# A change to a kernel

A Trainium2 kernel in raw Bass. Each change is traced through the code before it is run; then its result is given, and at the end why.

## The inputs

From the reference program:

~~~python
D_MODEL = 1024
BATCH = 1
SEQ = 256
DEPTH = 1
DEC_BATCH = 8
DEC_SEQ = 4
PAST_LEN = 256
PAGE_SIZE = 128
HEAD_DIM = 64
DSA_GROUPS = ((128, 1), (512, 4), (2048, 16))
DSA_HEADS = 4
DSA_BLOCK = 128
MOBA_HEADS = 4
MOBA_BLOCK = 256
MOBA_TOPK = 3
MOBA_Q_CHUNK = 64
ROT_DIM = HEAD_DIM // 4
ROPE_THETA = 500000.0
D_FF = -(-8 * D_MODEL // (3 * 256)) * 256
N_DSA_GROUPS = len(DSA_GROUPS)
DSA_WIDTH = N_DSA_GROUPS * DSA_HEADS * HEAD_DIM
DSA_OUT = DSA_HEADS * HEAD_DIM
MOBA_WIDTH = MOBA_HEADS * HEAD_DIM
W_IN_SPLITS = [DSA_WIDTH, 2 * DSA_WIDTH, 3 * DSA_WIDTH, 3 * DSA_WIDTH + MOBA_WIDTH,
               3 * DSA_WIDTH + 2 * MOBA_WIDTH, 3 * DSA_WIDTH + 3 * MOBA_WIDTH,
               3 * DSA_WIDTH + 3 * MOBA_WIDTH + D_MODEL]
W_IN_COLS = 3 * DSA_WIDTH + 3 * MOBA_WIDTH + 2 * D_MODEL
LN_EPS = 1e-5
ALPHA = (2 * DEPTH) ** 0.25
BETA = (8 * DEPTH) ** -0.25
kernel_name = "dilated_moba_gated_deepnorm_decoder_step"
_drawn_inputs = setup_inputs
def setup_inputs(seed: int = 0) -> dict:
    key = jax.random.key(seed)
    ks = jax.random.split(key, 24)
    f32 = jnp.float32
    nrm = lambda k, shape, s: jax.random.normal(k, shape, f32) * s
    n_pages = PAST_LEN // PAGE_SIZE
    n_used = DEC_BATCH * n_pages
    n_phys = n_used + max(1, n_used // 4)
    page_table = jax.random.permutation(ks[0], n_phys)[:n_used].reshape(DEC_BATCH, n_pages).astype(jnp.int32)
    lw = [min(w, PAST_LEN) for w, _ in DSA_GROUPS]
    return {
        'x_prompt': nrm(ks[1], (BATCH, SEQ, D_MODEL), 1.0),
        'x_sample': nrm(ks[2], (DEC_BATCH, DEC_SEQ, D_MODEL), 1.0),
        'cache_kv_a0': nrm(ks[3], (DEPTH, DEC_BATCH, lw[0], 2, DSA_HEADS, HEAD_DIM), 1.0),
        'cache_kv_a1': nrm(ks[4], (DEPTH, DEC_BATCH, lw[1], 2, DSA_HEADS, HEAD_DIM), 1.0),
        'cache_kv_a2': nrm(ks[5], (DEPTH, DEC_BATCH, lw[2], 2, DSA_HEADS, HEAD_DIM), 1.0),
        'cache_kv_b': nrm(ks[6], (DEPTH, n_phys, PAGE_SIZE, 2, MOBA_HEADS, HEAD_DIM), 1.0),
        'page_table': page_table,
        'c_prompt': nrm(ks[7], (BATCH, D_MODEL), 1.0),
        'c_sample': nrm(ks[8], (DEC_BATCH, D_MODEL), 1.0),
        'w_ada': nrm(ks[9], (DEPTH, D_MODEL, 6 * D_MODEL), 0.5 * D_MODEL ** -0.5),
        'b_ada': nrm(ks[10], (DEPTH, 6 * D_MODEL), 0.02),
        'w_in': nrm(ks[11], (DEPTH, D_MODEL, W_IN_COLS), D_MODEL ** -0.5),
        'w_pa': nrm(ks[12], (DEPTH, DSA_OUT, D_MODEL), DSA_OUT ** -0.5),
        'w_pb': nrm(ks[13], (DEPTH, MOBA_WIDTH, D_MODEL), MOBA_WIDTH ** -0.5),
        'w_o': nrm(ks[14], (DEPTH, D_MODEL, D_MODEL), BETA * D_MODEL ** -0.5),
        'ln1_g': 1.0 + nrm(ks[15], (DEPTH, D_MODEL), 0.02),
        'ln1_b': nrm(ks[16], (DEPTH, D_MODEL), 0.02),
        'w_up': nrm(ks[17], (DEPTH, D_MODEL, 2 * D_FF), D_MODEL ** -0.5),
        'w_down': nrm(ks[18], (DEPTH, D_FF, D_MODEL), BETA * D_FF ** -0.5),
        'ln2_g': 1.0 + nrm(ks[19], (DEPTH, D_MODEL), 0.02),
        'ln2_b': nrm(ks[20], (DEPTH, D_MODEL), 0.02),
    }
def setup_inputs(seed=0):
    import zlib
    import numpy as np
    out = dict(_drawn_inputs(seed))
    spreads = {}
    factors = {'cache_kv_b': 6.395, 'ln1_g': 7.707, 'ln1_b': 7.771, 'ln2_g': 8.014, 'ln2_b': 8.339}
    for name, (base, spread) in spreads.items():
        noise = np.random.default_rng([zlib.crc32(name.encode()), seed]).standard_normal(out[name].shape)
        drawn = base * np.exp(spread * noise) if base else spread * noise
        out[name] = __import__('jax').numpy.asarray(drawn.astype(out[name].dtype))
    for name, factor in factors.items():
        out[name] = (out[name] * factor).astype(out[name].dtype)
    return out
~~~

## The kernel

This version passes the check below. Parts that the changes do not touch are left out, as marked.

~~~python
import math
from contextlib import ExitStack
import concourse.bass as bass
from concourse import mybir
from concourse.alu_op_type import AluOpType as ALU
F32 = mybir.dt.float32
F32R = mybir.dt.float32r
ACT = mybir.ActivationFunctionType
D = 1024
KT = D // 128
PROMPT = 256
DEC_B, DEC_T = 8, 4
SAMPLE = DEC_B * DEC_T
# ... lines 14 to 17 left out
E = 64
ROT = E // 4
THETA = 500000.0
D_FF = -(-8 * D // (3 * 256)) * 256
FT = D_FF // 128
# ... lines 23 to 27 left out
SCALE = E ** -0.5
# ... lines 29 to 42 left out
def ropetables():
# ... lines 44 to 49 left out
    for base in (0, E):
# ... lines 51 to 55 left out
def prompt_mask(tile, group):
    import numpy as np
    q = tile * 128 + np.arange(128)[:, None]
    k = np.arange((tile + 1) * 128)[None, :]
    off = q - k
    ok = off >= 0
    if group < 3:
        ok = ok & (off <= WIN[group]) & (off % DIL[group] == 0)
    return np.where(ok, 0.0, NEG).astype(np.float32)
def row_of(r):
    return r // 32 + 4 * (r % 32 // 16), r % 16 // 4, r % 4
def sample_mask():
    import numpy as np
    b, _, t = row_of(np.arange(128))
    m = np.full((128, 832), NEG, np.float32)
    new_b, new_t = np.arange(SAMPLE) // DEC_T, np.arange(SAMPLE) % DEC_T
    def put(at, ok):
        m[:, at:at + ok.shape[1]] = np.where(ok, 0.0, NEG)
    put(0, np.arange(128)[None, :] >= t[:, None])
    put(160, np.arange(256)[None, :] % 4 == t[:, None])
    put(448, np.arange(64)[None, :] % 4 == t[:, None])
    put(544, np.ones((128, 256), bool))
    own = new_b[None, :] == b[:, None]
    put(128, own & (new_t[None, :] <= t[:, None]))
    put(416, own & (new_t[None, :] == t[:, None]))
    put(512, own & (new_t[None, :] == t[:, None]))
    put(800, own & (new_t[None, :] <= t[:, None]))
    return m
C_ID, C_ONE, C_ADA = 0, 128, 256
C_COS = C_ADA + 16
C_SIN = C_COS + TOK
C_MS = C_SIN + TOK
C_MA1 = C_MS + 832
C_MA0 = C_MA1 + 768
C_MB1 = C_MA0 + 384
C_MB0 = C_MB1 + 256
C_EPS = C_MB0 + 128
C_SELM = C_EPS + 1
C_SEL = C_SELM + 8
C_END = C_SEL + SAMPLE
def constants():
    import numpy as np
    c = np.zeros((128, C_END), np.float32)
    c[:, C_ID:C_ID + 128] = np.eye(128)
    c[:, C_ONE:C_ONE + 128] = 1.0 / D
    c[:, C_ADA:C_ADA + 9] = (np.arange(128) % 32)[:, None] == np.arange(9)[None, :]
    c[:, C_COS:C_COS + TOK], c[:, C_SIN:C_SIN + TOK] = ropetables()
    c[:, C_MS:C_MS + 832] = sample_mask()
    for g in range(3):
        c[:, C_MA1 + 256 * g:C_MA1 + 256 * (g + 1)] = prompt_mask(1, g)
        c[:, C_MA0 + 128 * g:C_MA0 + 128 * (g + 1)] = prompt_mask(0, g)
    c[:, C_MB1:C_MB1 + 256] = prompt_mask(1, 3)
    c[:, C_MB0:C_MB0 + 128] = prompt_mask(0, 3)
    c[:, C_EPS] = EPS
    b, h, t = row_of(np.arange(128))
    c[:, C_SELM:C_SELM + 8] = (b // 4 * 4 + h)[:, None] == np.arange(8)[None, :]
    c[:, C_SEL:C_SEL + SAMPLE] = (b * DEC_T + t)[:, None] == np.arange(SAMPLE)[None, :]
    return c
S_PIECES = [(0, 128), (160, 128), (288, 128), (448, 64), (544, 128), (672, 128), (128, 32), (416, 32), (512, 32), (800, 32)]
KEY_COLS = [(0, 128, 2, 0), (128, 256, 2, 160), (384, 64, 3, 0), (448, 256, 3, 96)]
NEW_AT = [(2, 128), (2, 416), (3, 64), (3, 352)]
V_PLACE = [(0, 2), (1, 2), (4, 0), (5, 0), (6, 0), (0, 3), (1, 3), (4, 1)]
SWAP = [(i + ROT // 2) % ROT if i < ROT else i for i in range(32)]
KV_LOADS = 3 + N_PAGES
KV_PLACES = 7
N_POOL_STORES = 8
def block_at(t, blk):
    if isinstance(blk, int):
        return t[:, blk, :]
    return t[:, bass.ds(blk, 1), :].rearrange("p a t -> p (a t)")
ADA_FIRST = (0, 4, 1, 5, 2, 6, 3, 7)
def ada_chunk(n):
    if n < MIX0:
        return ADA_FIRST[n]
    if n < GATE0:
        return N_ADA0 + (n - MIX0) // 2 if (n - MIX0) % 2 else None
    if ADA1 <= n < WO0:
        return 20 + n - ADA1
    if ADA2 <= n < ADA2 + 2:
# ... lines 135 to 143 left out
MIX_N = 12
ROPED = (0, 1, 2, 3, 4, 5, 9, 10)
class Count:
    def __init__(self, sem):
        self.sem, self.n = sem, 0
    def up(self, ins):
        ins.then_inc(self.sem, 1)
        self.n = self.n + 1
def q_blk(g, hp):
    return 2 * g + hp if g < 3 else 18 + hp
def k_blk(g, hp):
    return 6 + 2 * g + hp if g < 3 else 20 + hp
def v_blk(g, hp):
    return 12 + 2 * g + hp if g < 3 else 22 + hp
def gate_slot(g):
    return ([12, 13, 14, 15, 24, 25, 26, 27, 28, 29, 30, 31, 16, 17, 22, 23])[g]
GATES_EARLY = 3
UNITS = [(0, t, (h,)) for t in (1, 0) for h in range(4)] + [(1, t, (h, h + 1)) for t in (1, 0) for h in (0, 2)]
N_UNITS = len(UNITS)
def rows_before(u):
    return sum(len(heads) for _, _, heads in UNITS[:u])
def keys_of(u):
    br, t, _ = UNITS[u]
# ... lines 167 to 172 stand in the diff
    ctx = ExitStack()
    base = nc.sbuf_base if isinstance(nc.sbuf_base, int) else 0
    at = [(base + 63) // 64 * 64]
    def sb(name, shape, dt=F32, offset=None):
        size = 4
        for n in shape[1:]:
            size *= n
        if offset is None:
            offset = at[0]
            at[0] += (size + 31) // 32 * 32
        return nc.alloc_sbuf_tensor_at(name, list(shape), dt, offset=offset), offset
    xT, _ = sb("xT", [128, KT, TOK])
    act_hi, _ = sb("act_hi", [128, KT, TOK], F32R)
    act_lo, _ = sb("act_lo", [128, KT, TOK], F32R)
    raw, _ = sb("raw", [128, RAW, 2048])
    w_hi, _ = sb("w_hi", [128, SPLIT, 1024], F32R)
    w_lo, _ = sb("w_lo", [128, SPLIT, 1024], F32R)
    cst, _ = sb("cst", [128, C_END])
    qkvg, o_qkvg = sb("qkvg", [128, 32, TOK])
    kvin, _ = sb("kvin", [128, 2, 6, 256])
    kT, o_kT = sb("kT", [128, 1664])
    qz, o_qz = sb("qz", [128, 4, 2, 4, 48])
    tok, o_tok = sb("tok", [128, 3, 2, 1024])
    tmp, o_tmp = sb("tmp", [128, 3840])
    o_tokens, o_otok = sb("o_tokens", [128, 2, 2, 256])
    q_rows, _ = sb("q_rows", [128, 4, 2, 128], F32, o_otok)
    mod, _ = sb("mod", [128, 48, 9])
    rowbuf, _ = sb("rowbuf", [128, 3, 256])
    mod_t, _ = sb("mod_t", [128, 8, 9])
    c_z, _ = sb("c_z", [128, KT, 32])
    small, _ = sb("small", [128, 128])
    rows, _ = sb("rows", [64, 128])
    pages, _ = sb("pages", [1, DEC_B * N_PAGES], mybir.dt.int32)
    x_tok, _ = sb("x_tok", [128, 3, D], F32, o_tok)
    s_msk, _ = sb("s_msk", [128, 832], F32, o_tmp)
    s_prb, _ = sb("s_prb", [128, 832], F32, o_tmp + 832 * 4)
    s_prbT, _ = sb("s_prbT", [128, 10, 128], F32, o_qz)
    kc_a, _ = sb("kc_a", [128, 2, 704], F32, o_kT)
    kc_b, _ = sb("kc_b", [128, 2, 704], F32, o_tmp)
    newk, _ = sb("newk", [128, 2, 4, SAMPLE], F32, o_kT + 2 * 704 * 4)
    assert 2 * 704 + 2 * 4 * SAMPLE <= 1664
    msk, _ = sb("msk", [128, 768], F32, o_tmp)
    prb, _ = sb("prb", [128, 2, 768], F32, o_tmp + 768 * 4)
    prbT, _ = sb("prbT", [128, 2, 768], F32, o_tmp + 3 * 768 * 4)
    oT_hi, _ = sb("oT_hi", [128, 4, TOK], F32R, o_kT)
    oT_lo, _ = sb("oT_lo", [128, 4, TOK], F32R, o_qz)
    assert 4 * TOK <= 2 * 832 and 4 * TOK <= 4 * 2 * 4 * 48
    f_hi, _ = sb("f_hi", [128, FT, TOK], F32R, o_qkvg)
    f_lo, _ = sb("f_lo", [128, FT, TOK], F32R, o_qkvg + FT * TOK * 4)
    assert o_qkvg + 2 * FT * TOK * 4 <= o_tok
    ln_rows, _ = sb("ln_rows", [128, 2, D], F32, o_tok)
    y_tok, _ = sb("y_tok", [128, 3, D], F32, o_tok + 2 * D * 4)
    silu_t, _ = sb("silu_t", [128, 2, TOK], F32, o_tmp)
    f_t, _ = sb("f_t", [128, 2, TOK], F32, o_tmp + 2 * TOK * 4)
    rstd, _ = sb("rstd", [128, TOK], F32, o_tmp + 4 * TOK * 4)
    h_t, _ = sb("h_t", [128, 2, TOK], F32, o_tmp + 5 * TOK * 4)
    k_early, _ = sb("k_early", [128, 6, 256], F32, o_qkvg + 24 * TOK * 4)
    k_late, _ = sb("k_late", [128, 6, 256], F32, o_tmp + 3 * 768 * 4)
    v_more, _ = sb("v_more", [128, 6, 256], F32, o_kT)
    o_masked, _ = sb("o_masked", [128, 2, 512], F32, o_qkvg + 8 * TOK * 4)
    gated, _ = sb("gated", [128, 4, TOK], F32, o_tmp)
    shift, _ = sb("shift", [128, TOK], F32, o_tmp)
    off_mean, _ = sb("off_mean", [128, TOK], F32, o_tmp + TOK * 4)
    off_sq, _ = sb("off_sq", [128, TOK], F32, o_tmp + 2 * TOK * 4)
    h2_t, _ = sb("h2_t", [128, KT, TOK], F32, o_qkvg + 16 * TOK * 4)
    rope_t, _ = sb("rope_t", [128, 2, TOK], F32, o_tmp)
    ctok, _ = sb("ctok", [9, D], F32, o_tmp)
    lnp, _ = sb("lnp", [128, 80])
    st6, _ = sb("st6", [128, 3, 4, 6])
# ... lines 242 to 244 left out
    psum = nc.alloc_psum_tensor("psum", [128, 8, 512], F32)
    def sem(name):
        return nc.alloc_semaphore(name)
# ... lines 248 to 257 left out
    x_ready_act, x_ready_dve = sem("x_ready_act"), sem("x_ready_dve")
    rows_ready = sem("rows_ready")
    ada_row, ada_turned, ada_mod = sem("ada_row"), sem("ada_turned"), sem("ada_mod")
    h_ready, h_hi, h_lo = sem("h_ready"), sem("h_hi"), sem("h_lo")
    evicted, sin_done, cos_done, roped = sem("evicted"), sem("sin_done"), sem("cos_done"), sem("roped")
    x_scaled = sem("x_scaled")
    qz_zero, qz_ready = sem("qz_zero"), sem("qz_ready")
    tok_turned, v_tok, k_tok = sem("tok_turned"), sem("v_tok"), sem("k_tok")
    kt_turned, kt_x, kt_y, scored_s = sem("kt_turned"), sem("kt_x"), sem("kt_y"), sem("scored_s")
    max_s, exp_s, prob_s = sem("max_s"), sem("exp_s"), sem("prob_s")
    probT_turned, probT_s, pv_s = sem("probT_turned"), sem("probT_s"), sem("pv_s")
    scored, maxed, exped, turned, prbT_a, prbT_b, pv_done, o_ready = (sem(n) for n in (
        "scored", "maxed", "exped", "turned", "prbT_a", "prbT_b", "pv_done", "o_ready"))
    oT_turned, oT_h, oT_l = sem("oT_turned"), sem("oT_h"), sem("oT_l")
    gate_ready = sem("gate_ready")
    pab_done, gated_ready, merged, merged_hi, merged_lo = (sem(n) for n in (
        "pab_done", "gated_ready", "merged", "merged_hi", "merged_lo"))
    z_ready, shift_done, shift_ready, shifted, squared = (sem(n) for n in (
        "z_ready", "shift_done", "shift_ready", "shifted", "squared"))
    sums_done, off_ready, var_ready, std_ready, rstd_ready = (sem(n) for n in (
        "sums_done", "off_ready", "var_ready", "std_ready", "rstd_ready"))
    centred = sem("centred")
    centred_s, h2s_ready, pool_step, x1_scaled = (sem(n) for n in ("centred_s", "h2s_ready", "pool_step", "x1_scaled"))
    x1_ready, h2_ready, h2_hi, h2_lo = (sem(n) for n in ("x1_ready", "h2_ready", "h2_hi", "h2_lo"))
    silu_ready, f_ready, f_hi_ready, f_lo_ready = sem("silu_ready"), sem("f_ready"), sem("f_hi_ready"), sem("f_lo_ready")
    down_done, z2_ready, z2_turned = sem("down_done"), sem("z2_ready"), sem("z2_turned")
    masks_in, new_keys = sem("masks_in"), sem("new_keys")
    z2_kept, y_scaled, y_gained, y_done_pool = sem("z2_kept"), sem("y_scaled"), sem("y_gained"), sem("y_done_pool")
    var2, std2, rs2, y_norm, y_done = sem("var2"), sem("std2"), sem("rs2"), sem("y_norm"), sem("y_done")
    dve_link = Count(sem("dve_link"))
    sp_past = sem("sp_past")
    def raw_need(n, slot):
        extra = sum(1 for m in (PAB0, PAB0 + 1) if m % RAW == slot and n >= m)
        return 16 * (n // RAW + 1 + extra)
    UP_PAIRS = 3
    UP_TRIPS = PAIRS // UP_PAIRS
    w_in_v = w_in.rearrange("(k p) n -> p k n", p=128)
    w_ada_v = w_ada.rearrange("(k p) n -> p k n", p=128)
    w_o_v = w_o.rearrange("(k p) n -> p k n", p=128)
    w_up_v = w_up.rearrange("(k p) n -> p k n", p=128)
    w_pa_v = w_pa.rearrange("(k p) n -> p k n", p=128)
    w_pb_v = w_pb.rearrange("(k p) n -> p k n", p=128)
    w_down_v = w_down.rearrange("(k p) n -> p k n", p=128)
    def raw8(slot):
        return raw[:, slot, :].rearrange("p (k n) -> p k n", k=8)
    def raw_half(n_static_slot, hh, by_rows):
        if by_rows:
            return raw[:, n_static_slot, 1024 * hh:1024 * hh + 1024]
        return raw8(n_static_slot)[:, :, 128 * hh:128 * hh + 128]
    def kv_place(b, kind):
        return (b % 4, b // 4) if kind == 0 else V_PLACE[b]
    def kv_tiles(b, kind, tile, n=1):
        place, _ = kv_place(b, kind)
        if place < 5:
# ... lines 312 to 324 left out
    def split_hi(act, nb, slot4, rslot, hh, need, by_rows=False):
# ... lines 326 to 331 left out
        nc.scalar.activation(part(w_hi, slot4, by_rows), raw_half(rslot, hh, by_rows), ACT.Copy).then_inc(hi_ready, 1)
# ... lines 333 to 365 left out
    def _(sp):
# ... lines 367 to 369 left out
        def free_slot(n):
# ... lines 371 to 373 left out
            elif m >= 0:
                sp.wait_ge(lo_ready, FIRST_HALF[m + 1])
        def load(n, slot, src, dst):
            free_slot(n)
            sp.dma_start(dst, src).then_inc(raw_in[slot], 16)
# ... lines 379 to 394 left out
        def load_kv(b, kind):
# ... lines 396 to 398 left out
            src = cache_a[2][b, :, kind, :].rearrange("(g r) c -> g r c", r=16)[:, 0:4, :]
            sp.dma_start(kv_tiles(b, kind, 5)[0:64, 0, :], src).then_inc(s, 16)
# ... lines 401 to 404 left out
        def load_static(n):
            if ada_chunk(n) is not None:
                load_ada(n)
            elif n < PAB0:
                col = 3072 + 256 * (n - GATE0)
                load(n, n % RAW, w_in_v[:, :, col:col + 256], raw8(n % RAW))
            elif n < WO0:
# ... lines 412 to 415 left out
            elif n < UP_FIRST:
# ... lines 417 to 422 left out
        for n in range(MIX0, GATE0):
# ... lines 424 to 430 left out
            elif ada_chunk(n) is None:
# ... lines 432 to 474 left out
        for n in range(DOWN0, DOWN0 + 12):
            c, hcol = (n - DOWN0) % 6, (n - DOWN0) // 6
            nk = min(4, FT - 4 * c)
            dst = raw[:, n % RAW, 0:512 * nk].rearrange("p (k n) -> p k n", k=nk)
            load(n, n % RAW, w_down_v[:, 4 * c:4 * c + nk, 512 * hcol:512 * hcol + 512], dst)
        def store_prompt(t, c0, done):
            sp.wait_ge(done, t + 1)
            sp.dma_start(y_prompt[0, 128 * t:128 * t + 128, c0:c0 + 512], y_tok[:, t, c0:c0 + 512]).then_inc(y_stored, 16)
# ... lines 483 to 492 left out
    def mm3(out, hi_l, lo_l, hi_r, lo_r, start, stop):
        nc.tensor.matmul(out, hi_l, hi_r, start=start, stop=False, skip_group_check=True)
        nc.tensor.matmul(out, hi_l, lo_r, start=False, stop=False, skip_group_check=True)
        return nc.tensor.matmul(out, lo_l, hi_r, start=False, stop=stop, skip_group_check=True)
    def unit_mm(pe, nb, slot, bank, rhs_ready=None, before=0):
# ... lines 498 to 506 left out
    def ada_mm(pe, n):
        i, slot, bank = N_ADA_BEFORE[n], n % RAW, ada_bank(N_ADA_BEFORE[n])
# ... lines 509 to 511 left out
        for k in range(KT):
            q = 32 * (k % 4)
            mm = nc.tensor.matmul(psum[q:q + 32, bank, 0:256], c_z[:, k, :], raw8(slot)[:, k, :], start=(k < 4), stop=(k >= 4),
                                  skip_group_check=True)
        mm.then_inc(ada_used, 1)
    def ada_turn(pe, i):
        pe.wait_ge(ada_row, i + 1)
        for hh in range(2):
            mm = nc.tensor.matmul(psum[:, ada_bank(i), 256 + 9 * hh:256 + 9 * hh + 9], rowbuf[:, i % 3, 128 * hh:128 * hh + 128],
                                  cst[:, C_ADA:C_ADA + 9], start=True, stop=True, skip_group_check=True)
# ... lines 522 to 525 left out
    def _(pe):
# ... lines 527 to 563 left out
        for j in range(8):
# ... lines 565 to 568 left out
            for kind in range(2):
# ... lines 570 to 574 left out
                else:
                    pe.wait_ge(roped, k_blk(g, hp) + 1 if g < 3 else 15 + hp)
                    if j >= 2:
                        pe.wait_ge(k_tok, j - 1)
                blk = (v_blk if kind == 0 else k_blk)(g, hp)
                for t in range(2):
                    nc.tensor.transpose(psum[:, bank, 128 * t:128 * t + 128], qkvg[:, blk, 128 * t:128 * t + 128], ident)
                nc.tensor.transpose(psum[0:SAMPLE, bank, 256:384], qkvg[:, blk, PROMPT:TOK], ident).then_inc(tok_turned, 1)
# ... lines 583 to 585 left out
        def keys_turn(i):
# ... lines 587 to 594 left out
            for n, (tile, nr, _) in enumerate(kv_pieces()):
# ... lines 596 to 600 left out
        def sample_scores(quad):
# ... lines 602 to 606 left out
            for g, (c0, n, bank, o0) in enumerate(KEY_COLS):
                for q in range(4):
                    mm = nc.tensor.matmul(psum[32 * q:32 * q + 32, bank, o0:o0 + n], qz[:, g, hp, q, 16 * half:16 * half + 32],
                                          keys_at(q)[:, c0:c0 + n], start=(quad == 0 and g in (0, 2)), stop=(quad == 3),
                                          skip_group_check=True)
            mm.then_inc(scored_s, 1)
        def new_scores():
            pe.wait_ge(new_keys, 24)
            for g, (bank, o0) in enumerate(NEW_AT):
                for hp in range(2):
                    nc.tensor.matmul(psum[:, bank, o0:o0 + SAMPLE], q_rows[:, g, hp, :], newk[:, hp, g, :], start=False, stop=(hp == 1),
                                     skip_group_check=True)
        def gate(g):
            pe.wait_ge(acc_free[g % 2], 12 + g // 2)
            unit_mm(pe, H_GATE + g, g % SPLIT, g % 2)
        for i in range(6):
            keys_turn(i)
        sample_scores(0)
        keys_turn(6)
        keys_turn(7)
        gate(0)
        sample_scores(1)
        gate(1)
        keys_turn(8)
        keys_turn(9)
        gate(2)
        for i in range(10, 14):
            keys_turn(i)
        sample_scores(2)
        keys_turn(14)
        keys_turn(15)
        new_scores()
        sample_scores(3)
# ... lines 640 to 646 stand in the diff
        def sample_values(half):
            if half == 1:
                pe.wait_ge(masked_s, 1)
            for g in range(4):
                nc.tensor.matmul(psum[:, 7, 256 * (g // 3):256 * (g // 3) + 256], s_prbT[0:SAMPLE, 6 + g, :],
                                 tok[0:SAMPLE, 2, 1, 256 * g:256 * g + 256], start=(g == 0), stop=False,
                                 skip_group_check=True)
            for q in range(4):
                place, before = kv_place(4 * half + q, 1)
                pe.wait_ge(kv_in[place], 16 * KV_LOADS * (before + 1))
            for n, (tile, nr, br) in enumerate(((0, 128, 0), (1, 128, 0), (2, 128, 0), (5, 64, 0), (3, 128, 1), (4, 128, 1))):
                for q in range(4):
                    mm = nc.tensor.matmul(psum[32 * q:32 * q + 32, 7, 256 * br:256 * br + 256],
# ... lines 660 to 678 stand in the diff
            if u == 0:
                pe.wait_ge(probT_s, 2)
            else:
# ... lines 682 to 688 stand in the diff
            br, t, heads = UNITS[u]
            pe.wait_ge(prbT_a, u + 1)
            pe.wait_ge(prbT_b, min(u + 1, 4))
            if u >= 1:
                pe.wait_ge(o_ready, u)
            groups, n = (0, 1, 2) if br == 0 else (3,), 0
            for i, h in enumerate(heads):
                for g in groups:
                    for kb in range(t + 1):
                        mm = nc.tensor.matmul(psum[:, 6, E * i:E * i + E], prbT[:, u % 2, 128 * n:128 * n + 128],
                                              tok[:, kb, 1, 256 * g + E * h:256 * g + E * h + E],
                                              start=(g == groups[0] and kb == 0), stop=(g == groups[-1] and kb == t),
                                              skip_group_check=True)
                        n += 1
            mm.then_inc(pv_done, 1)
        def outputs_turn(br):
            for f in range(2):
                for t in range(2):
                    mm = nc.tensor.transpose(psum[:, 3 - br, 256 * f + 128 * t:256 * f + 128 * t + 128],
                                             o_tokens[:, t, br, 128 * f:128 * f + 128], ident)
            mm.then_inc(oT_turned, 1)
        for s in range(1, 16):
            if s + 2 < 16:
# ... lines 712 to 721 stand in the diff
                prompt_values(s - 4)
            if s in (8, 13):
                sample_values(s // 13)
            if s == 14:
                pe.wait_ge(o_ready, 8)
                pe.wait_ge(maxed, 16)
                outputs_turn(0)
        pe.wait_ge(masked_s, 2)
        for f in range(4):
            for half in range(2):
                mm = nc.tensor.matmul(psum[:, 7, SAMPLE * f:SAMPLE * f + SAMPLE], o_masked[:, half, 128 * f:128 * f + 128],
                                      cst[:, C_SEL:C_SEL + SAMPLE], start=(f == 0 and half == 0), stop=(half == 1),
                                      skip_group_check=True)
        mm.then_inc(sel_done, 1)
        ada_mm(pe, ADA1)
        pe.wait_ge(o_ready, N_UNITS)
        outputs_turn(1)
        ada_mm(pe, ADA1 + 1)
        ada_turn(pe, 20)
        for h in range(4):
            nb = H_PAB + h
            pe.wait_ge(lo_ready, nb + 1)
            if h == 0:
# ... lines 745 to 761 left out
        def ones_mm(bank, src, m, first, last):
            return nc.tensor.matmul(psum[:, bank, 0:TOK], ones, src[:, m, :], start=first, stop=last)
        def sums(n):
# ... lines 765 to 767 left out
            mm = ones_mm(6, qkvg[:, 8:16, :], m, n == 0, n == KT - 1)
# ... lines 769 to 809 left out
        def up_pair(j, second=False):
            for q in range(4):
# ... lines 812 to 814 left out
                elif q < 2:
# ... lines 816 to 836 left out
        def down_mm(hcol, kk, m):
# ... lines 838 to 845 left out
            elif kk == FT - 2:
# ... lines 847 to 869 left out
    def _(act):
# ... lines 871 to 873 left out
        def ada_rows(i):
            act.wait_ge(ada_used, i + 1)
            nc.scalar.activation(rowbuf[:, i % 3, :], psum[:, ada_bank(i), 0:256], ACT.Copy).then_inc(ada_row, 1)
        def h_leading(k):
            act.wait_ge(h_ready, k + 1)
            nc.scalar.activation(act_hi[:, k, :], qkvg[:, k, :], ACT.Copy).then_inc(h_hi, 1)
        for i in range(N_ADA0):
            ada_rows(i)
            if i == 4:
                for j in range(2):
                    act.wait_ge(turned_x, j + 1)
                    nc.scalar.activation(xT[:, 4 * j:4 * j + 4, 0:128], psum[:, 1 + j, :].rearrange("p (k c) -> p k c", c=128),
                                         ACT.Copy).then_inc(x_ready_act, 1)
# ... lines 887 to 894 left out
        for c in range(MIX_N):
            for hh in range(2):
# ... lines 897 to 899 left out
                if c in ROPED:
                    act.wait_ge(half_used, nb + 1)
                    nc.scalar.activation(qkvg[:, 2 * c + hh, :], psum[:, hh, 0:TOK], ACT.Copy).then_inc(evicted, 1)
# ... lines 903 to 906 left out
        for j in range(8):
            act.wait_ge(tok_turned, 2 * j + 1)
            bank = 2 * (1 - j % 2)
            nc.scalar.activation(tok[:, 0:2, 1, 128 * j:128 * j + 128],
                                 psum[:, bank, 0:256].rearrange("p (t c) -> p t c", t=2), ACT.Copy)
            nc.scalar.activation(tok[0:SAMPLE, 2, 1, 128 * j:128 * j + 128], psum[0:SAMPLE, bank, 256:384],
                                 ACT.Copy).then_inc(v_tok, 1)
        def gate_copy(g):
# ... lines 915 to 917 left out
            nc.scalar.activation(qkvg[:, gate_slot(g), :], psum[:, g % 2, 0:TOK], ACT.Copy).then_inc(acc_free[g % 2], 1)
        for i in range(16):
# ... lines 920 to 922 left out
            nc.scalar.activation(keys_at(i % 4)[:, 0:384], psum[:, 4 + 2 * (i % 2), 0:384], ACT.Copy).then_inc(kt_x, 1)
            if i in (5, 7):
                hi_static(act, H_GATE + i // 2)
            if i in (7, 9):
                gate_copy(i - 7)
            if i == 7:
                gate_copy(1)
            if i in (11, 13):
                hi_static(act, H_GATE + (i - 3) // 2)
        for br, (c0, c1) in enumerate(((0, 544), (544, 832))):
            act.wait_ge(max_s, br + 1)
            nc.scalar.activation(s_prb[:, c0:c1], s_msk[:, c0:c1], ACT.Exp, bias=small[:, 4 + br:5 + br], scale=SCALE,
                                 accum_out=small[:, 6 + br:7 + br]).then_inc(exp_s, 1)
        def softmax_exp(u):
            if u >= 2:
                act.wait_ge(turned, u - 1)
            if u == 0:
                act.wait_ge(probT_turned, 3)
            for i in range(len(UNITS[u][2])):
                r, n = rows_before(u) + i, keys_of(u)
                act.wait_ge(maxed, r + 1)
                nc.scalar.activation(prb[:, u % 2, i * n:i * n + n], msk[:, i * n:i * n + n], ACT.Exp,
                                     bias=small[:, 16 + r:17 + r], scale=SCALE, accum_out=small[:, 32 + r:33 + r]).then_inc(exped, 1)
        def prbT_copy(u):
            act.wait_ge(turned, u + 1)
# ... lines 948 to 954 stand in the diff
        for s in range(1, 16):
            if s + 2 < 16:
                gate_copy(s + 2)
                hi_static(act, H_GATE + s + 2 + AHEAD)
            if s == 2:
# ... lines 960 to 966 stand in the diff
            if 2 <= s < N_UNITS + 2:
                softmax_exp(s - 2)
            if 3 <= s < N_UNITS + 3:
                prbT_copy(s - 3)
            if s == 14:
                act.wait_ge(acc_free[0], 20)
                act.wait_ge(acc_free[1], 20)
                sigmoids(12, 16)
                sigmoids(28, 32)
            if s == 15:
                sigmoids(24, 28)
                sigmoids(16, 18)
                sigmoids(22, 24)
        def oT_leading(br):
            act.wait_ge(oT_turned, br + 1)
            nc.scalar.activation(oT_hi[:, 2 * br:2 * br + 2, 0:PROMPT], psum[:, 3 - br, :].rearrange("p (k c) -> p k c", c=PROMPT),
                                 ACT.Copy).then_inc(oT_h, 1)
        oT_leading(0)
        act.wait_ge(sel_done, 1)
        nc.scalar.activation(oT_hi[:, :, PROMPT:TOK], psum[:, 7, 0:4 * SAMPLE].rearrange("p (k c) -> p k c", c=SAMPLE),
                             ACT.Copy).then_inc(oT_h, 1)
        ada_rows(20)
        oT_leading(1)
        ada_rows(21)
        for h in range(4):
            hi_static(act, H_PAB + h + AHEAD)
            if h % 2 == 1:
                for m in range(2 * h - 2, 2 * h + 2):
                    act.wait_ge(merged, m + 1)
                    nc.scalar.activation(act_hi[:, m, :], qkvg[:, m, :], ACT.Copy).then_inc(merged_hi, 1)
        def square(m, ready, value):
            act.wait_ge(ready, value)
            nc.scalar.activation(qkvg[:, 8 + m, :], xT[:, m, :], ACT.Square).then_inc(squared, 1)
        for m in range(KT):
            if m < AHEAD:
                hi_static(act, H_WO + m + AHEAD)
            if m == SHIFT_BLOCKS:
                act.wait_ge(shift_done, 1)
                nc.scalar.activation(shift[:], psum[:, 2, 0:TOK], ACT.Copy, scale=float(KT // SHIFT_BLOCKS)).then_inc(shift_ready, 1)
# ... lines 1006 to 1019 left out
        nc.scalar.activation(small[:, 70:71], cst[:, C_EPS:C_EPS + 1], ACT.Sqrt)
        act.wait_ge(sums_done, 1)
        nc.scalar.activation(off_sq[:], psum[:, 3, 0:TOK], ACT.Square).then_inc(off_ready, 1)
        nc.scalar.activation(off_mean[:], psum[:, 3, 0:TOK], ACT.Copy).then_inc(off_ready, 1)
        act.wait_ge(var_ready, 1)
        nc.scalar.activation(rstd[:], off_sq[:], ACT.Sqrt, bias=cst[:, C_EPS:C_EPS + 1]).then_inc(std_ready, 1)
# ... lines 1026 to 1031 left out
        def h2_sample_leading(part_n, k0, k1):
            act.wait_ge(h2s_ready, part_n)
            nc.scalar.activation(act_hi[:, k0:k1, PROMPT:TOK], h2_t[:, k0:k1, PROMPT:TOK], ACT.Copy).then_inc(h2_hi, 1)
# ... lines 1035 to 1041 left out
        def up_pair(j, k, i):
            for q in range(4):
# ... lines 1044 to 1054 left out
                if q >= 2:
                    fi = j * 2 + (q - 2)
                    act.wait_ge(f_ready, fi + 1)
                    nc.scalar.activation(block_at(f_hi, fi), f_t[:, q - 2, :], ACT.Copy).then_inc(f_hi_ready, 1)
# ... lines 1059 to 1073 left out
        for t in range(3):
            nt = 128 if t < 2 else SAMPLE
            act.wait_ge(z2_turned, 10 + t)
            nc.scalar.activation(y_tok[0:nt, t, 0:512], psum[0:nt, t, :], ACT.Copy).then_inc(z2_kept, 1)
        nc.scalar.activation(small[:, 70:71], cst[:, C_EPS:C_EPS + 1], ACT.Sqrt)
        for t in range(3):
            nt = 128 if t < 2 else SAMPLE
            act.wait_ge(var2, t + 1)
            nc.scalar.activation(small[0:nt, 60 + t:61 + t], small[0:nt, 51 + 2 * t:52 + 2 * t], ACT.Sqrt,
                                 bias=cst[0:nt, C_EPS:C_EPS + 1]).then_inc(std2, 1)
# ... lines 1084 to 1088 left out
    def _(dve):
        V = nc.vector
# ... lines 1091 to 1104 left out
        def modulate_samples(dst, src, k, sh, sc):
            by_b = lambda i: mod[:, 8 * i + k:8 * i + k + 2, 1:9].unsqueeze(3).broadcast_to([128, 2, DEC_B, DEC_T])
            d4 = dst[:, k:k + 2, PROMPT:TOK].rearrange("p k (b t) -> p k b t", t=DEC_T)
            s4 = src[:, k:k + 2, PROMPT:TOK].rearrange("p k (b t) -> p k b t", t=DEC_T)
            link(V.tensor_tensor(d4, s4, by_b(sc), ALU.mult))
            link(V.tensor_tensor(d4, d4, by_b(sh), ALU.add))
        def modulate_prompt(dst, src, m, sh, sc, done):
            V.tensor_scalar(dst[:, m, 0:PROMPT], src[:, m, 0:PROMPT], mod[:, 8 * sc + m, 0:1], mod[:, 8 * sh + m, 0:1],
                            ALU.mult, ALU.add).then_inc(done, 1)
        def rest_of(src, m, leading, done):
            dve.wait_ge(leading, m + 1)
            V.tensor_tensor(act_lo[:, m, :], src[:, m, :], act_hi[:, m, :].bitcast(F32), ALU.subtract).then_inc(done, 1)
        def modulate_pair(p):
            dve.wait_ge(ada_mod, 2 * p + 2)
            modulate_samples(qkvg, xT, 2 * p, 0, 1)
            modulate_prompt(qkvg, xT, 2 * p, 0, 1, h_ready)
            modulate_prompt(qkvg, xT, 2 * p + 1, 0, 1, h_ready)
        for i in range(N_ADA0):
# ... lines 1123 to 1136 left out
            if i == 6:
                for k in range(6):
                    rest_of(qkvg, k, h_hi, h_lo)
        modulate_pair(3)
        lo_static(dve, H_MIX)
        rest_of(qkvg, 6, h_hi, h_lo)
        rest_of(qkvg, 7, h_hi, h_lo)
# ... lines 1144 to 1150 left out
        def rope_last(blk, ru, hh):
            dve.wait_ge(sin_done, ru + 1)
            dve.wait_ge(cos_done, ru + 1)
            V.tensor_tensor(block_at(qkvg, blk), block_at(qkvg, blk), rope_t[:, hh, :], ALU.add).then_inc(roped, 1)
        def queries_by_row(g):
            for hp in range(2):
                for h2 in range(2):
                    dst = qz[E * h2:E * h2 + E, g, hp, :, :].rearrange("p q (s c) -> p q s c", c=16)
                    dst = dst[:, :, 0:3:2, 8 * hp + 4 * h2:8 * hp + 4 * h2 + 4]
                    src = qkvg[E * h2:E * h2 + E, q_blk(g, hp), PROMPT:TOK].rearrange("p (s q t) -> p q s t", s=2, t=4)
                    ins = V.tensor_copy(dst, src)
            ins.then_inc(qz_ready, 1)
        dve.wait_ge(tables_in, 16)
        for c in range(MIX_N):
            ru = 2 * ROPED.index(c) if c in ROPED else None
            for hh in range(2):
# ... lines 1167 to 1169 left out
                else:
                    dve.wait_ge(half_used, nb + 1)
                    V.tensor_copy(qkvg[:, 2 * c + hh, :], psum[:, hh, 0:TOK]).then_inc(acc_free[hh], 1)
# ... lines 1173 to 1193 left out
        dve.wait_ge(masks_in, 16)
        for i in range(16):
            dve.wait_ge(kt_turned, i + 1)
            if i >= 4:
                dve.wait_ge(scored_s, i // 4)
            V.tensor_copy(keys_at(i % 4)[:, 384:704], psum[:, 5 + 2 * (i % 2), 0:320]).then_inc(kt_y, 1)
            if i in (5, 7):
                lo_static(dve, H_GATE + i // 2)
            if i in (11, 13):
                lo_static(dve, H_GATE + (i - 3) // 2)
            if i == 9:
                dve.wait_ge(ada_mod, N_ADA0 + MIX_N)
                gain, bias = (lnp[:, c:c + 8].unsqueeze(2).broadcast_to([128, 8, 9]) for c in (48, 56))
                link(V.tensor_tensor(mod_t[:, :, :], mod[:, 32:40, :], bias, ALU.mult))
                link(V.tensor_tensor(mod[:, 24:32, :], mod[:, 24:32, :], mod_t[:, :, :], ALU.add))
                link(V.tensor_tensor(mod[:, 32:40, :], mod[:, 32:40, :], gain, ALU.mult))
        dve.wait_ge(scored_s, 4)
        for j, (c0, c1, bank, o0) in enumerate(((0, 448, 2, 0), (448, 544, 3, 0), (544, 832, 3, 96))):
            ins = V.tensor_tensor_reduce(s_msk[:, c0:c1], psum[:, bank, o0:o0 + c1 - c0], cst[:, C_MS + c0:C_MS + c1],
                                         1.0, -3.0e38, ALU.add, ALU.max, small[:, j:j + 1])
            link(ins)
        link(V.tensor_tensor(small[:, 1:2], small[:, 0:1], small[:, 1:2], ALU.max))
        V.tensor_scalar(small[:, 4:5], small[:, 1:2], -SCALE, None, ALU.mult).then_inc(max_s, 1)
# ... lines 1217 to 1223 stand in the diff
                dve.wait_ge(exped, rows_before(u))
# ... lines 1225 to 1231 stand in the diff
        def prbT_copy(u):
            n = cols_of(u)
            if n > 512:
# ... lines 1235 to 1241 stand in the diff
            dve.wait_ge(exped, r1)
            link(V.reciprocal(small[:, 96 + r0:96 + r1], small[:, 32 + r0:32 + r1]))
            dve.wait_ge(pv_done, u + 1)
            for i, h in enumerate(heads):
                ins = V.tensor_scalar(o_tokens[:, t, br, E * h:E * h + E], psum[:, 6, E * i:E * i + E],
                                      small[:, 96 + r0 + i:97 + r0 + i], None, ALU.mult)
            ins.then_inc(o_ready, 1)
# ... lines 1249 to 1255 stand in the diff
                                      psum[:, 7, 256 * br:256 * br + 256].rearrange("p (j e) -> p j e", e=E), pick, ALU.mult)
            ins.then_inc(masked_s, 1)
        def oT_rest(br):
            dve.wait_ge(oT_h, 1 if br == 0 else 3)
            V.tensor_tensor(oT_lo[:, 2 * br:2 * br + 2, 0:PROMPT], psum[:, 3 - br, :].rearrange("p (k c) -> p k c", c=PROMPT),
                            oT_hi[:, 2 * br:2 * br + 2, 0:PROMPT].bitcast(F32), ALU.subtract).then_inc(oT_l, 1)
        for s in range(1, 16):
            if s == 1:
                dve.wait_ge(exp_s, 2)
                link(V.reciprocal(small[:, 10:12], small[:, 6:8]))
                for br, (c0, c1) in enumerate(((0, 544), (544, 832))):
                    V.tensor_scalar(s_prb[:, c0:c1], s_prb[:, c0:c1], small[:, 10 + br:11 + br], None, ALU.mult).then_inc(prob_s, 1)
                lo_static(dve, H_GATE + 6)
            if s + 2 < 16:
                lo_static(dve, H_GATE + s + 2 + AHEAD)
            if 2 <= s < N_UNITS + 2:
                softmax_max(s - 2)
            if 3 <= s < N_UNITS + 3:
                prbT_copy(s - 3)
            if s >= 4:
                out_copy(s - 4)
            if s == 9:
                own_rows(0)
# ... lines 1279 to 1286 left out
        def merged_rest(m):
            dve.wait_ge(merged_hi, m + 1)
            V.tensor_tensor(act_lo[:, m, :], qkvg[:, m, :], act_hi[:, m, :].bitcast(F32), ALU.subtract).then_inc(merged_lo, 1)
        for h in range(4):
            dve.wait_ge(gate_ready, (1, 2, 3, 5)[h])
            for m in range(4):
# ... lines 1293 to 1299 left out
                gate = qkvg[:, gate_slot(blk + 8 * (h % 2)), :]
                dst = gated[:, m, :] if h % 2 else qkvg[:, blk, :]
# ... lines 1302 to 1403 left out
        def piece(t, q):
            nt = 128 if t < 2 else SAMPLE
            src = y_tok[0:nt, t, 256 * q:256 * q + 256] if q < 2 else psum[0:nt, t + 3 * (q - 2), 0:256]
            dve_link.up(V.bn_stats(st6[0:nt, t, q, :], src))
# ... lines 1408 to 1442 left out
        def biased(t, c0, scaled):
            nt = 128 if t < 2 else SAMPLE
            dve.wait_ge(y_scaled, scaled)
            V.scalar_tensor_tensor(y_tok[0:nt, t, c0:D], y_tok[0:nt, t, c0:D], small[0:nt, 63 + t:64 + t],
                                   ln_rows[0:nt, 1, c0:D], ALU.mult, ALU.add).then_inc(y_done, 1)
# ... lines 1448 to 1455 left out
    def _(pool):
# ... lines 1457 to 1459 left out
        def cos_mult(blk, ru):
            pool.wait_ge(evicted, ru + 1)
            nc.gpsimd.tensor_tensor(block_at(qkvg, blk), block_at(qkvg, blk), cst[:, C_COS:C_COS + TOK], ALU.mult).then_inc(cos_done, 1)
# ... lines 1463 to 1469 left out
        for g in range(4):
            for hp in range(2):
                nc.gpsimd.tensor_copy(newk[:, hp, g, :], qkvg[:, k_blk(g, hp), PROMPT:TOK]).then_inc(new_keys, 1)
        for h2 in range(2):
            pool.wait_ge(new_keys, 8 * h2 + 8)
            for g in range(4):
                for hp in range(2):
                    dst = q_rows[E * h2:E * h2 + E, g, hp, :].rearrange("p (q s c) -> p q s c", s=2, c=16)
                    src = qkvg[E * h2:E * h2 + E, q_blk(g, hp), PROMPT:TOK].rearrange("p (s q t) -> p q s t", s=2, t=4)
                    nc.gpsimd.tensor_copy(dst[:, :, :, 8 * hp + 4 * h2:8 * hp + 4 * h2 + 4], src).then_inc(new_keys, 1)
        pool.wait_ge(new_keys, 24)
        nc.gpsimd.tensor_scalar(xT[:], xT[:], ALPHA, None, ALU.mult).then_inc(x_scaled, 1)
        for kind, turned_to, done in ((0, k_tok, stored_k), (1, v_tok, stored_v)):
            pool.wait_ge(turned_to, 8)
            for g in range(4):
# ... lines 1485 to 1489 left out
                src = tok[0:SAMPLE, 2, kind, 256 * g:256 * g + 256]
                pool.dma_start(dst, src).then_inc(done, 16)
        for m in range(KT):
            pool.wait_ge(gated_ready, 8 * (m // 4) + 4 + m % 4 + 1)
            nc.gpsimd.tensor_tensor(qkvg[:, m, :], qkvg[:, m, :], gated[:, m % 4, :], ALU.add).then_inc(merged, 1)
# ... lines 1495 to 1511 left out
        def h2_sample(k0, k1):
            nk = k1 - k0
            hs, by_token = h2_t[:, k0:k1, PROMPT:TOK], rstd[:, PROMPT:TOK].unsqueeze(1).broadcast_to([128, nk, SAMPLE])
            hs4 = hs.rearrange("p k (b t) -> p k b t", t=DEC_T)
            by_batch = lambda i: mod[:, 8 * i + k0:8 * i + k1, 1:9].unsqueeze(3).broadcast_to([128, nk, DEC_B, DEC_T])
# ... lines 1517 to 1549 left out
_OUTS = [(1, PROMPT, D), (DEC_B, DEC_T, D)] + \
        [(1, 1, min(w, PROMPT), 2, 4, E) for w in WIN] + [(1, 1, PROMPT, 2, 4, E)] + \
        [(1, DEC_B, b, 2, 4, E) for b in BUF] + [(1, DEC_B, DEC_T, 2, 4, E)]
def kernel(**inputs):
# ... lines 1554 to 1564 left out
    outs = [nc.dram_tensor(f"out_{i}", shape, F32, kind="ExternalOutput").ap() for i, shape in enumerate(_OUTS)]
# ... lines 1566 to 1577 left out
~~~

## The check

Each version is built for the chip and then run in the instruction-level simulator with its race detector on. The run must end, and the outputs must be finite and agree with the reference within bounds. A version can fail by a data race, a semaphore race, a deadlock, NaN or inf, wrong values, a read of memory that it has not written, or a refusal by the build. The simulator fills memory that was never written with NaN and refuses most reads of bytes that still belong to an earlier tile.

## Change 1, to the kernel above

~~~diff
--- before.py
+++ after.py
@@ -167,6 +167,17 @@
     return (3 if br == 0 else 1) * 128 * (t + 1)
 def cols_of(u):
     return keys_of(u) * len(UNITS[u][2])
+def scores_of(s):
+    if 2 <= s < 10:
+        return (s - 2, s - 1) if s % 2 == 0 else ()
+    return (s - 2,) if s < N_UNITS + 2 else ()
+def scored_by(u):
+    return u // 2 + 1 if u < 8 else u - 3
+def score_col(u, i):
+    br, t, _ = UNITS[u]
+    return (768 if t else 512) * (u % 2) if br == 0 else 512 * i
+def turn_banks(u):
+    return (5, 7) if u < 4 else (4, 5)
 def build(nc, x_prompt, x_sample, cache_a, cache_rows, cache_b, page_table, c_prompt, c_sample, w_ada, b_ada, w_in,
           w_pa, w_pb, w_o, ln1_g, ln1_b, w_up, w_down, ln2_g, ln2_b, const,
           y_prompt, y_sample, kv_prompt, kv_sample):
@@ -640,7 +651,7 @@
         def sample_probs_turn():
             pe.wait_ge(prob_s, 2)
             for n, (c0, nc_) in enumerate(S_PIECES):
-                mm = nc.tensor.transpose(psum[0:nc_, 4 + n // 4, 128 * (n % 4):128 * (n % 4) + 128],
+                mm = nc.tensor.transpose(psum[0:nc_, 5 + n // 4, 128 * (n % 4):128 * (n % 4) + 128],
                                          s_prb[:, c0:c0 + nc_], ident)
                 if n in (3, 7, 9):
                     mm.then_inc(probT_turned, 1)
@@ -660,19 +671,19 @@
                                           s_prbT[0:nr, n, 32 * q:32 * q + 32], kv_tiles(4 * half + q, 1, tile)[0:nr, 0, :],
                                           start=False, stop=(n == 5), skip_group_check=True)
             mm.then_inc(pv_s, 1)
-        def prompt_scores(u):
-            br, t, heads = UNITS[u]
-            if u >= 1:
-                pe.wait_ge(maxed, rows_before(u))
+        def prompt_scores(us):
+            if us[0] >= 1:
+                pe.wait_ge(maxed, rows_before(us[0]))
+            br, t, _ = UNITS[us[0]]
             nk = 128 * (t + 1)
-            for i, h in enumerate(heads):
-                p0, c0 = E * (h % 2), 512 * i
-                for g in ((0, 1, 2) if br == 0 else (3,)):
-                    mm = nc.tensor.matmul(psum[:, 2 + c0 // 512, c0 % 512:c0 % 512 + nk],
-                                          qkvg[p0:p0 + E, q_blk(g, h // 2), 128 * t:128 * t + 128],
-                                          qkvg[p0:p0 + E, k_blk(g, h // 2), 0:nk], start=True, stop=True,
-                                          skip_group_check=True)
-                    c0 += nk
+            for n, g in enumerate((0, 1, 2) if br == 0 else (3,)):
+                for u in us:
+                    for i, h in enumerate(UNITS[u][2]):
+                        p0, c0 = E * (h % 2), score_col(u, i) + nk * n
+                        mm = nc.tensor.matmul(psum[:, 2 + c0 // 512, c0 % 512:c0 % 512 + nk],
+                                              qkvg[p0:p0 + E, q_blk(g, h // 2), 128 * t:128 * t + 128],
+                                              qkvg[p0:p0 + E, k_blk(g, h // 2), 0:nk], start=True, stop=True,
+                                              skip_group_check=True)
             mm.then_inc(scored, 1)
         def prompt_turn(u):
             pe.wait_ge(exped, rows_before(u + 1))
@@ -682,7 +693,7 @@
                 pe.wait_ge(prbT_a, u)
                 pe.wait_ge(prbT_b, min(u, 4))
             for n in range(cols_of(u) // 128):
-                mm = nc.tensor.transpose(psum[:, 4 + n // 4, 128 * (n % 4):128 * (n % 4) + 128],
+                mm = nc.tensor.transpose(psum[:, turn_banks(u)[n // 4], 128 * (n % 4):128 * (n % 4) + 128],
                                          prb[:, u % 2, 128 * n:128 * n + 128], ident)
             mm.then_inc(turned, 1)
         def prompt_values(u):
@@ -712,10 +723,10 @@
                 gate(s + 2)
             if s == 2:
                 pe.wait_ge(max_s, 2)
-                prompt_scores(0)
+                prompt_scores(scores_of(s))
                 sample_probs_turn()
-            if 3 <= s < N_UNITS + 2:
-                prompt_scores(s - 2)
+            elif scores_of(s):
+                prompt_scores(scores_of(s))
             if 3 <= s < N_UNITS + 3:
                 prompt_turn(s - 3)
             if 4 <= s < N_UNITS + 4:
@@ -948,7 +959,7 @@
             if u >= 2:
                 act.wait_ge(pv_done, u - 1)
             n = min(512, cols_of(u))
-            nc.scalar.activation(prbT[:, u % 2, 0:n], psum[:, 4, 0:n], ACT.Copy).then_inc(prbT_a, 1)
+            nc.scalar.activation(prbT[:, u % 2, 0:n], psum[:, turn_banks(u)[0], 0:n], ACT.Copy).then_inc(prbT_a, 1)
         def sigmoids(c0, c1):
             nc.scalar.activation(qkvg[:, c0:c1, :], qkvg[:, c0:c1, :], ACT.Sigmoid).then_inc(gate_ready, 1)
         hi_static(act, H_GATE + 6)
@@ -960,7 +971,7 @@
                 for n0, n1, rows_n, turned_n in ((0, 3, 128, 1), (3, 4, 64, 1), (4, 6, 128, 2), (6, 8, SAMPLE, 2), (8, 10, SAMPLE, 3)):
                     act.wait_ge(probT_turned, turned_n)
                     c0 = 128 * (n0 % 4)
-                    src = psum[0:rows_n, 4 + n0 // 4, c0:c0 + 128 * (n1 - n0)].rearrange("p (k c) -> p k c", c=128)
+                    src = psum[0:rows_n, 5 + n0 // 4, c0:c0 + 128 * (n1 - n0)].rearrange("p (k c) -> p k c", c=128)
                     ins = nc.scalar.activation(s_prbT[0:rows_n, n0:n1, :], src, ACT.Copy)
                     if n1 in (8, 10):
                         ins.then_inc(probT_s, 1)
@@ -1217,7 +1228,7 @@
         V.tensor_scalar(small[:, 5:6], small[:, 2:3], -SCALE, None, ALU.mult).then_inc(max_s, 1)
         def softmax_max(u):
             br, t, heads = UNITS[u]
-            dve.wait_ge(scored, u + 1)
+            dve.wait_ge(scored, scored_by(u))
             if u == 0:
                 dve.wait_ge(probT_turned, 3)
             else:
@@ -1225,7 +1236,7 @@
             n, m0 = keys_of(u), ((C_MA0, C_MA1), (C_MB0, C_MB1))[br][t]
             for i in range(len(heads)):
                 r = rows_before(u) + i
-                src = psum[:, 2:4, :].rearrange("p b c -> p (b c)")[:, 512 * i:512 * i + n]
+                src = psum[:, 2:5, :].rearrange("p b c -> p (b c)")[:, score_col(u, i):score_col(u, i) + n]
                 link(V.tensor_tensor_reduce(msk[:, i * n:i * n + n], src, cst[:, m0:m0 + n], 1.0, -3.0e38, ALU.add, ALU.max,
                                             small[:, 112 + r:113 + r]))
                 V.tensor_scalar(small[:, 16 + r:17 + r], small[:, 112 + r:113 + r], -SCALE, None, ALU.mult).then_inc(maxed, 1)
@@ -1235,7 +1246,7 @@
                 dve.wait_ge(turned, u + 1)
                 if u >= 2:
                     dve.wait_ge(pv_done, u - 1)
-                V.tensor_copy(prbT[:, u % 2, 512:n], psum[:, 5, 0:n - 512]).then_inc(prbT_b, 1)
+                V.tensor_copy(prbT[:, u % 2, 512:n], psum[:, turn_banks(u)[1], 0:n - 512]).then_inc(prbT_b, 1)
         def out_copy(u):
             br, t, heads = UNITS[u]
             r0, r1 = rows_before(u), rows_before(u + 1)
@@ -1249,7 +1260,7 @@
         def own_rows(half):
             dve.wait_ge(pv_s, half + 1)
             if half == 0:
-                dve.wait_ge(scored, 8)
+                dve.wait_ge(scored, scored_by(7))
             pick = cst[:, C_SELM + 4 * half:C_SELM + 4 * half + 4].unsqueeze(2).broadcast_to([128, 4, E])
             for br in range(2):
                 ins = V.tensor_tensor(o_masked[:, half, 256 * br:256 * br + 256].rearrange("p (j e) -> p j e", e=E),
~~~

### Trace

1. The diff, hunk by hunk.
- New helpers: `scores_of(s)`, `scored_by(u)`, `score_col(u, i)`, `turn_banks(u)`.
- `sample_probs_turn`: PSUM banks 4 to 6 become 5 to 7.
- `prompt_scores(us)`: a tuple of units, columns from `score_col` in banks 2 to 4, one `scored` increment per call, wait on `maxed` from `us[0]`.
- `prompt_turn`: banks from `turn_banks`, (5, 7) for u < 4, else (4, 5).
- PE stage loop: `s == 2` calls `prompt_scores(scores_of(s))`; the guard `3 <= s < N_UNITS + 2` becomes `elif scores_of(s)`.
- ScalarE `prbT_copy` and the `s_prbT` copies: new banks.
- VectorE `softmax_max`: wait `scored_by(u)`, source over `psum[:, 2:5, :]`; `prbT_copy`: new bank; `own_rows(0)`: wait `scored_by(7)`.

2. Column arithmetic. Units 0 to 3 are (0, 1, one head) with 768 keys, 4 to 7 are (0, 0, one head) with 384, and 8 to 11 hold two heads with 256, 256, 128, 128 keys each. Unit 0 takes columns 0 to 767: bank 2, and bank 3 up to 255. Unit 1 starts at 768: bank 3 from 256, then bank 4 at 0 and 256. Each matmul is 256 wide and none crosses a bank. Unit 4 uses bank 2, unit 5 bank 3. The flattened view `psum[:, 2:5, :]` reads 768 to 1535 for unit 1, matching the writes.

3. Do start flags clear live sums? Every prompt score matmul has `start=True, stop=True` and nothing accumulates over them. The Trainium skill's PSUM page says that such a start clears bits and not data, so unit 1's write in bank 3 leaves unit 0's columns intact.

4. Counts as intended. Pairs at s=2, 4, 6, 8 give `scored` 1 to 4; s=10 to 13 give 5 to 8. `scored_by(0)`=1, `scored_by(2)`=2, `scored_by(7)`=4, `scored_by(8)`=5, `scored_by(11)`=8. These agree, provided no other call increments `scored`.

5. Is there another call? The loop is `for s in range(1, 16)`, so s=1 must be evaluated. In `scores_of(1)`, `2 <= s < 10` is false, and control reaches `return (s - 2,) if s < N_UNITS + 2 else ()`. With N_UNITS = 12, 1 < 14 holds and the result is `(-1,)`, a non-empty tuple. In the loop, `s == 2` is false, and `elif scores_of(s):` is true. `prompt_scores((-1,))` is therefore issued. The removed guard `3 <= s` had excluded s=1.

6. What that call does. `us[0] >= 1` is false, so there is no wait on `maxed`. `UNITS[-1]` is (1, 0, (2, 3)). nk=128, g=3, columns `score_col(-1, i)` = 512*i: 0 and 512. It writes `psum[:, 2, 0:128]` and `psum[:, 3, 0:128]` from query block 19 and key block 21, legal operands, then increments `scored` to 1. Python indexing with -1 raises nothing, so the build has no reason here to stop.

7. Who holds banks 2 and 3 then? `sample_scores(3)` has just finished the decode scores there. VectorE does `dve.wait_ge(scored_s, 4)` and then reads bank 2 columns 0 to 447, bank 3 columns 0 to 95 and bank 3 from 96 on, with `tensor_tensor_reduce` into `s_msk`. The last of these is followed by the increments of `max_s`. PE's wait `pe.wait_ge(max_s, 2)` sits under `if s == 2`, after the s=1 call in queue order.

8. Can `gate(3)`, issued at s=1 ahead of the call, order it after those reads? It waits on `acc_free[1]` for 12 + 1, which counts the mixing evictions and ScalarE's `gate_copy(1)`, called in the keys loop at i=7. ScalarE there does not depend on VectorE's maximum. `unit_mm`'s waits are left out; the split pieces for H_GATE + 3 come from `hi_static` and `lo_static` at i=7 (7 // 2 = 3), both ahead of VectorE's wait on `scored_s` 4. The VectorE split after the maxima is H_GATE + 6, not needed by gate 3. Nothing printed puts the reads before the PE writes.

9. The result is two engines on the same bytes, bank 2 columns 0 to 127 and bank 3 columns 0 to 127, with a write against a read and no edge. PE's own earlier work before the call is one gate unit, so the accesses can also overlap in time; the PSUM page states that a TensorE write against a VectorE read of one bank and quadrant is a collision. If the write wins, decode scores are replaced too.

10. A second consequence. The stray increment shifts `scored` by one. The pair (0, 1) brings it to 2, which satisfies `scored_by(2)` = 2 before units 2 and 3 are scored. VectorE's `softmax_max(2)` then waits only on `exped` 2. PE issues `prompt_scores((2, 3))` at s=4 after `maxed` 2, with nothing ordering it before that read. This is another race over banks 2 and 3. All increments come from PE in its order, so this is not a race between incrementers.

11. Remaining banks, briefly. Decode probability turns use bank 5 (n 0 to 3), 6 (4 to 7), 7 (8, 9), and the ScalarE source `5 + n0 // 4` matches. `prompt_turn(0)` takes banks 5 and 7 after `probT_s` 2. `sample_values(0)` uses bank 7 at s=8, after `prompt_turn(4)` at s=7 waited for `prbT_b` 4, which covers unit 3's read of bank 7. Unit 4's turn in bank 4 waits `exped` 5, after unit 3's maximum has read bank 4. These close.

12. Could it hang? At s=4 PE waits `maxed` 2. `softmax_max(1)` needs `exped` 1, and `softmax_exp(0)` needs `probT_turned` 3 from s=2. At s=6 `maxed` 4 needs `exped` 3, whose `turned` 1 comes from s=3. No cycle appears, and an extra increment only loosens waits.

13. Weighing. The stray `prompt_scores((-1,))` at s=1 is certain to be issued, and its unordered writes to banks 2 and 3 against the decode maxima come before any output could be compared. The shifted `scored` count adds later races, and wrong values would follow behind them. The forecast is a data race reported first, on PSUM bank 2 or 3.

Verdict before the run: it fails with a data race (chance of passing: 3 in 100).

### Result

The version failed with a data race.

~~~text
PsumBankConflict: PSUM bank conflict (core 0): PE WRITE(psum) and the earlier DVE READ(psum) both use PSUM bank 2, partitions 0-31, and nothing orders them: the earlier instruction is DVE instruction #189 and engine PE is only synchronized with DVE instructions through #188.
Prior Instruction I-5869 : DVE TENSOR_TENSOR_REDUCE_ADD_MAX wait:S[scored_s]>=4 out=[dt.float32@s_msk_72_set:[[832, 128], [1, 448]], dt.float32@small_68_set:[[128, 128], [1, 1]]] in=[dt.float32@psum_set+1024:[[4096, 128], [1, 448]], dt.float32@cst_55_set+848:[[3257, 128], [1, 448]], -300000000000000000000000000000000000000, 1] isa_opcode=174 verify=True op_name=TENSOR_TENSOR_REDUCE_ADD_MAX rd1_en=True subdim=0 shape=CustomDveShape.TTSS imm2=0.0 row=1 perf_max=0 stateful=False 
Current Instruction I-2034 :  PE Matmult out=[dt.float32@psum_set+1024:[[4096, 128], [1, 128]]] in=[dt.float32@qkvg_56_set+6048:[[9216, 64], [1, 128]], dt.float32@qkvg_56_set+5472:[[9216, 64], [1, 128]]] start_tensor_calc=True stop_tensor_calc=True tile_size=(64, 128) tile_position=(0, 0) 
~~~

## Trying a fix

Step 5 found the call, steps 6 to 9 its effect. PE I-2034 writes psum+1024, bank 2, from qkvg+5472 and +6048, blocks 19 and 21 at 288 columns: unit -1. DVE #189, I-5869, reads that bank; PE knows only #188. `scores_of(1)` must be empty.

~~~diff
--- before.py
+++ after.py
@@ -171,5 +171,5 @@
     if 2 <= s < 10:
         return (s - 2, s - 1) if s % 2 == 0 else ()
-    return (s - 2,) if s < N_UNITS + 2 else ()
+    return (s - 2,) if 10 <= s < N_UNITS + 2 else ()
 def scored_by(u):
     return u // 2 + 1 if u < 8 else u - 3
~~~

Stage 1 issues no prompt scores, so the first writes to banks 2 to 4 follow `max_s` 2. Four pair calls and four single calls bring `scored` to 8, matching `scored_by`. Pairs wait for every earlier maximum, and the turns' moves among banks 4, 5 and 7 appear covered. The remaining risk is a second fault in the new bank layout or a left-out user of those banks; it weighs little. Chance of passing: 92 in 100.

The patched version failed with a data race.

~~~text
PsumBankConflict: PSUM bank conflict (core 0): PE WRITE(psum) and the earlier PE WRITE(psum) both use PSUM bank 3, partitions 0-31, and nothing orders them: the earlier instruction is PE instruction #1147 and engine PE is only synchronized with PE instructions through #1097. PSUM collision: two Tensor Engine matmuls from different row tiles (stationary operands at SBUF partitions 64 and 0, tiling mode 64x128) write the same PSUM bank quadrant (partitions 0-127 and 0-127) without ordering. The PE array runs different row tiles of one tiling mode concurrently; on trn2 this is NRT error 1004 (PSUM_COLLISION) at 4 or more fp32 columns per matmul and silently wrong sums at 1-2 columns. Order the two with a semaphore wait, or put them on different banks. (neuron-cc's scheduler fences such pairs, in a pass concourse does not run; Tile serializes the accesses to each PSUM bank.)
[cut]
~~~

### A second try, on top of the first

The first fault is gone; another that it hid now shows. The message names two PE writes to bank 3, operands at partitions 64 and 0; it is cut before the instructions. The likely pair is in `prompt_scores((0, 1))`. At n=0 unit 1, `p0` 64, writes bank 3 columns 256 to 511; at n=2 unit 0, `p0` 0, writes columns 0 to 255. The change put both units in one call, removing the `maxed` wait between them. PE #1147 fits: with 24 matmuls in each of two gates, #1098 to #1145, the call's second matmul is #1147. Units 2 and 3 repeat the slip. A repair must await the earlier write. Two 768-column units fill three banks exactly, so separate banks do not fit; a wait keeps pairing and layout.

~~~diff
--- before.py
+++ after.py
@@ -273,4 +273,5 @@
     evicted, sin_done, cos_done, roped = sem("evicted"), sem("sin_done"), sem("cos_done"), sem("roped")
     x_scaled = sem("x_scaled")
+    bank_shared = sem("bank_shared")
     qz_zero, qz_ready = sem("qz_zero"), sem("qz_ready")
     tok_turned, v_tok, k_tok = sem("tok_turned"), sem("v_tok"), sem("k_tok")
@@ -681,8 +682,12 @@
                     for i, h in enumerate(UNITS[u][2]):
                         p0, c0 = E * (h % 2), score_col(u, i) + nk * n
+                        if us[0] < 4 and n == 2 and u == us[0]:
+                            pe.wait_ge(bank_shared, us[0] // 2 + 1)
                         mm = nc.tensor.matmul(psum[:, 2 + c0 // 512, c0 % 512:c0 % 512 + nk],
                                               qkvg[p0:p0 + E, q_blk(g, h // 2), 128 * t:128 * t + 128],
                                               qkvg[p0:p0 + E, k_blk(g, h // 2), 0:nk], start=True, stop=True,
                                               skip_group_check=True)
+                        if us[0] < 4 and n == 0 and u == us[-1]:
+                            mm.then_inc(bank_shared, 1)
             mm.then_inc(scored, 1)
         def prompt_turn(u):
~~~

The new semaphore rises on unit 1's and unit 3's first matmul, and PE waits for counts 1 and 2 before units 0 and 2 write their last third into bank 3. Each increment precedes its wait in queue order, so no cycle arises, and `scored` keeps its counts. Later pairs use one bank per head. The risks are another unordered row-tile pair or trouble from one more semaphore; both look small. Chance of passing: 88 in 100.

The patched version passed the check.

The run confirms the two patches together: the stage-1 call is gone and bank 3's row-tile writes are ordered. The patched version was not run on a chip. The new wait cures the second fault: it orders unit 1's first group before unit 0's third, likewise for units 3 and 2, and keeps the pairing. The pair was inferred, since the message is cut before the instructions; the pass bears it out, because the second patch orders only that pair and its repeat in units 2 and 3. The gates' 24 matmuls each were a guess at the left-out body of `unit_mm`. The second try's "A repair must await the earlier write" is too strong: two heads of one parity have the same `p0`, so a pair made of such heads would share a bank from one row tile and meet no such hazard.

## Why change 1 failed

The deciding rule, that TensorE and VectorE accesses to one bank and quadrant need an order, comes from the message and the Trainium skill's PSUM page. Before the change `3 <= s` kept every prompt score behind `pe.wait_ge(max_s, 2)`. A chip could be harmed: by that page the accesses collide if they overlap, and a write that lands before the read replaces scores still to be read.

The second fault has its own rule, from the same page: TensorE writes from different row tiles of one tiling mode may not meet in one bank and quadrant, and queue order alone does not order them. Before the change each unit had its own call, and `pe.wait_ge(maxed, rows_before(u))` stood between two units that shared a bank.

The trace in hindsight. The forecast was right. Step 5 decided it by evaluating `scores_of(1)`; steps 6 to 9 gave the blocks, banks and missing edge that the message prints. The result settles step 8's doubt over the left-out waits of `unit_mm`: nothing there covers DVE #189. Step 10's shifted `scored` count follows from the code, but no run shows it; the patched version lacks it.

One omission: steps 3 and 11 test bits and buffer reuse, not row tiles. The run of the first try reported that hazard in bank 3 once the stray call was gone.

To carry over. When a helper replaces a loop guard, evaluate it at every loop index, below the first intended one too: a negative Python index issues real instructions, skips waits guarded by `>= 1`, and adds an increment. When calls are merged, ask what the wait between them ordered, row tiles that share a bank included.
